# A change to a kernel

A Trainium2 kernel in Tile for eight cores. Each change is traced through the code before it is run; then its result is given, and at the end why.

## The inputs

From the reference program:

~~~python
D_MODEL = 1024
BATCH = 1
SEQ = 1024
DEPTH = 2
CHUNK = 64
N_A_LAYERS = DEPTH // 2
N_B_LAYERS = DEPTH - N_A_LAYERS
HEAD_DIM = 64
MEM_TOKENS = 256
MEM_HEADS = 4
MEM_WIDTH = MEM_HEADS * HEAD_DIM
MIX_WIDTH = D_MODEL
LRU_WIDTH = MIX_WIDTH - MEM_WIDTH
RG_BLOCKS = 8
RG_BLOCK_WIDTH = LRU_WIDTH // RG_BLOCKS
CONV_WIDTH = 4
RG_C = 8.0
SWA_HEADS = LRU_WIDTH // HEAD_DIM
SWA_KV_HEADS = 4
SWA_GROUP = SWA_HEADS // SWA_KV_HEADS
SWA_Q_WIDTH = SWA_HEADS * HEAD_DIM
SWA_KV_WIDTH = SWA_KV_HEADS * HEAD_DIM
WINDOW = 128
WINDOW_CHUNKS = WINDOW // CHUNK
BAND = WINDOW_CHUNKS * CHUNK
D_FF = 4 * D_MODEL
N_BUCKETS = 32
MAX_DISTANCE = 128
EPS = 1e-6
NEG_INF = -1e30
kernel_name = 'yoco_rglru_swa_sink_hybrid'
~~~

The reference program's inputs, by name, type and shape, before any split over the cores:

~~~text
x: bfloat16 [1, 1024, 1024]
mem: bfloat16 [1, 256, 1024]
mem_norm_g: bfloat16 [1024]
mix_norm_g: bfloat16 [2, 1024]
mlp_norm_g: bfloat16 [2, 1024]
w_mem_kv: bfloat16 [2, 1024, 512]
w_out: bfloat16 [2, 1024, 1024]
w1: bfloat16 [2, 1024, 4096]
w2: bfloat16 [2, 4096, 1024]
a_w_in: bfloat16 [1, 1024, 1792]
a_conv_w: bfloat16 [1, 4, 768]
a_conv_b: bfloat16 [1, 768]
a_gx_w: bfloat16 [1, 8, 96, 96]
a_gx_b: bfloat16 [1, 768]
a_ga_w: bfloat16 [1, 8, 96, 96]
a_ga_b: bfloat16 [1, 768]
a_lambda: bfloat16 [1, 768]
kv_norm_g: bfloat16 [1024]
w_kv_shared: bfloat16 [1024, 512]
b_w_in: bfloat16 [1, 1024, 1024]
b_sinks: bfloat16 [1, 12]
rel_bias: bfloat16 [32, 12]
final_norm_g: bfloat16 [1024]
~~~

## The kernel

This version passes the check below. Parts that the changes do not touch are left out, as marked.

~~~python
import numpy as np
from concourse import mybir, bass
from concourse.libnrt import PhysicalAddress, get_dma_mask_from_physical, logical_to_physical_core_id
from concourse.masks import make_identity
BF = mybir.dt.bfloat16
F16 = mybir.dt.float16
F32 = mybir.dt.float32
AF = mybir.ActivationFunctionType
ALU = mybir.AluOpType
AX = mybir.AxisListType
ENG = mybir.EngineType
D = 1024
EPS = 1e-6
FI = 256.0
def input_shard_spec():
    return {
        "w1": (None, None, "hbm"),
        "w2": (None, "hbm", None),
        "w_mem_kv": ("core_a", None, ("core_b", "hbm")),
    }
def _buckets(rel):
    n = -rel
    half = 16
    ret = (n < 0).astype(np.int32) * half
    n = np.abs(n)
    large = 8 + (np.log(np.maximum(n, 1) / 8) / np.log(128 / 8) * 8).astype(np.int32)
    large = np.minimum(large, half - 1)
    return ret + np.where(n < 8, n, large)
def _phys(arm, r):
    lg = arm.logical
    return logical_to_physical_core_id(lg - lg % 8 + r, arm.node_id_4, trn_type="TRN2")
def _mask(arm, a, b):
    return get_dma_mask_from_physical(_phys(arm, a), _phys(arm, b))
def _send(cc, arm, dst, src, sem, target):
    pr = _phys(arm, target)
    pa = PhysicalAddress.from_phys(pr)
    m = get_dma_mask_from_physical(arm.pa.phys, pr)
    cc.remote_dma(dst, src, remote_sem=sem, pid=pa.pnc, routing_id=pa.rid, dma_engine_mask=m)
def _inc(arm, a, b):
    return bin(_mask(arm, a, b)).count("1")
def kernel(tc, ins, outs):
    nc = tc.nc
    V, S, T, G, SP = nc.vector, nc.scalar, nc.tensor, nc.gpsimd, nc.sync
# ... lines 44 to 50 left out
    bk = _buckets(np.arange(191) - 127)
# ... lines 52 to 54 left out
    fd = nc.dram_tensor("fbias", [12, 192], BF)
    gath = nc.dram_tensor("gath", [8, 128, 1024], BF)
    with tc.sbuf_pool(name="c", bufs=1) as cp, tc.sbuf_pool(name="w", bufs=1) as wp, \
         tc.sbuf_pool(name="b", bufs=6) as bp, tc.sbuf_pool(name="m", bufs=1) as mp, \
         tc.psum_pool(name="ps", bufs=4) as pp, tc.psum_pool(name="acc", bufs=4) as ap_:
        def ps(shape, dt=F32):
            return pp.tile(shape, dt, name="ps", tag="ps")
        def acc(shape=(128, 4, 128)):
            return [ap_.tile(list(shape), F32, name="acc", tag="acc") for _ in range(2)]
        def big(shape, dt=F32, name="big"):
            return bp.tile(shape, dt, name=name, tag="big")
        ident = cp.tile([128, 128], F16, name="ident")
        identb = cp.tile([128, 128], BF, name="identb")
        identS = cp.tile([128, 128], F16, name="identS")
        onesb = cp.tile([128, 128], BF, name="onesb")
        jm = cp.tile([128, 128], BF, name="jm")
        swp = cp.tile([128, 128], F16, name="swp")
        dumm = cp.tile([1, 8], F32, name="dumm")
        kvs = cp.tile([128, 256], F16, name="kvs")
        kvg = cp.tile([128, 8, 256], F16, name="kvg")
        pk = cp.tile([128, 12], F32, name="pk")
        pkg = cp.tile([128, 8, 12], F32, name="pkg")
        hown = cp.tile([128, 9, 128], F16, name="hown")
        hoth = cp.tile([128, 9, 128], F16, name="hoth")
        psend = cp.tile([128, 1024], F16, name="psend")
        precv = cp.tile([128, 1024], F16, name="precv")
        ksend = cp.tile([128, 2, 64], F16, name="ksend")
        kh = cp.tile([128, 2, 64], F16, name="kh")
        vown = cp.tile([128, 256], F16, name="vown")
        vb0 = cp.tile([128, 256], F16, name="vb0")
        xown = cp.tile([128, 1024], BF, name="xown", tag="xown")
        xhal = big([3, 1024], BF, name="xhal")
        mt = cp.tile([128, 16], F32, name="mt")
        gr16 = cp.tile([16, 128], BF, name="gr16")
        gr = cp.tile([32, 128], BF, name="gr")
        cw30 = cp.tile([30, 128], BF, name="cw30")
        xrT = cp.tile([128, 6, 131], F16, name="xrT", tag="xrT")
        xcT = cp.tile([128, 6, 128], F16, name="xcT")
        dg = cp.tile([128, 6, 4, 128], BF, name="dg", tag="dg")
        gw = cp.tile([128, 2, 3, 2, 384], BF, name="gw", tag="gw")
        brow = cp.tile([6, 3, 128], BF, name="brow")
        bsel = cp.tile([6, 6, 128], BF, name="bsel")
        onesf = cp.tile([128, 128], F32, name="onesf")
        dgr = mp.tile([128, 128], F32, name="dgr", tag="KT")
        dgh = mp.tile([3, 4], F32, name="dgh")
        st0 = mp.tile([128, 2], F32, name="st0")
        memt = big([128, 2, 1024], BF, name="memt")
        rb = cp.tile([32, 12], BF, name="rb")
        skb = cp.tile([128, 12], BF, name="skb")
        ohf = cp.tile([32, 192], F32, name="ohf")
        ohs = cp.tile([32, 192], BF, name="ohs")
        fsb = cp.tile([12, 192], BF, name="fsb")
        wm = wp.tile([128, 8, 128], BF, name="wm")
        win = wp.tile([128, 8, 1792], BF, name="win", tag="win")
        wo = wp.tile([128, 8, 1024], BF, name="wo", tag="wo")
        gT = cp.tile([128, 48], F32, name="gT")
        gmix0, gmix1, gmem, gmlp0, gmlp1, gkv = (gT[:, 8 * i:8 * i + 8] for i in range(6))
        cwT = cp.tile([128, 30], F32, name="cwT")
        AA = cp.tile([128, 6, 9], F32, name="AA")
        HH = cp.tile([128, 6, 9], F32, name="HH")
        zz = cp.tile([128, 128], F32, name="zz")
        cs = cp.tile([128, 6], F32, name="cs")
        sk8 = cp.tile([128, 12], F32, name="sk8")
        g1 = cp.tile([128, 16], F32, name="g1")
        aw = ins["a_w_in"][0].rearrange("(k p) c -> p k c", p=128)
        def table(func):
            S.activation(dumm[:, 4:5], dumm[:, 0:1], func)
        hist = []
        def sync_dep(inst, on, why):
            tc.add_manual_dep(inst.ins, on.ins.name, mybir.DependencyInfo(mybir.DependencyClass.Sync, mybir.DependencyReason.DATA), reason=why)
        def wdma(out, in_, depth=3, after=None):
            i = SP.dma_start(out=out, in_=in_)
            if len(hist) >= depth:
                sync_dep(i, hist[-depth], "bounded prefetch")
            if after is not None:
                sync_dep(i, after, "prefetch window")
            hist.append(i)
            return i
        def load_w1(l, qs, first=None):
            out = []
            for q in qs:
                t = wp.tile([128, 8, 512], BF, name="w1", tag=f"w1{q}")
                src = ins["w1"][l].rearrange("(k p) c -> p k c", p=128)
                for h in range(2):
                    wdma(t[:, :, h * 256:h * 256 + 256], src[:, :, q * 512 + h * 256:q * 512 + h * 256 + 256], after=first)
                    first = None
                out.append(t)
            return out
        def load_w2(l):
            out = []
            for q in range(4):
                t = wp.tile([128, 4, 1024], BF, name="w2", tag=f"w2{q}")
                for h in range(2):
                    r0_ = q * 512 + h * 256
                    wdma(t[:, 2 * h:2 * h + 2, :], ins["w2"][l, r0_:r0_ + 256, :].rearrange("(k p) c -> p k c", p=128))
                out.append(t)
            return out
        def transp(xn, idn, dt):
            t = ps([128, 8, 128], dt)
            for k in range(8):
                T.transpose(t[:, k, :], xn[:, k * 128:(k + 1) * 128], idn[:])
            return t
        def evac_g(dst, src, g, k0=0, n=8, dve=5):
            w = src.shape[2]
            V.tensor_tensor(dst[:, k0:k0 + dve, :], src[:, 0:dve, :], g[:, k0:k0 + dve].unsqueeze(2).to_broadcast([128, dve, w]), ALU.mult)
            for i in range(dve, n):
                S.activation(dst[:, k0 + i, :], src[:, i, :], AF.Copy, scale=g[:, k0 + i:k0 + i + 1])
        def evac_T(dst, A, g):
            for i in range(2):
                evac_g(dst, A[i], g, 4 * i, 4, 4)
        def rstd_bcast(sq, w, tag):
            t = ps([128, w])
            for k in range(8):
                T.matmul(t[:], lhsT=onesb[:], rhs=sq[:, k, :], start=(k == 0), stop=(k == 7))
            r = mp.tile([128, w], F32, name="rb_", tag=tag)
            S.activation(r[:], t[:], AF.Sqrt, scale=1.0 / D, bias=EPS)
            V.reciprocal(r[:], r[:])
            return r
        with tc.manual_schedule(), tc.collective(
# ... lines 174 to 185 left out
            def load_gate(j, wn, sel):
                src = ins[wn][0].rearrange("(g m) h k -> m h g k", g=2)
                for m, i, p0, p1, h0 in [((0, 0, 0, 96, 0), (1, 0, 96, 128, 0), (1, 1, 0, 64, 32), (2, 1, 64, 128, 0), (2, 2, 0, 32, 64), (3, 2, 32, 128, 0))[e] for e in sel]:
                    SP.dma_start(out=gw[p0:p1, j, i, :, 96 * m:96 * m + 96], in_=src[m, h0:h0 + p1 - p0, :, :])
            def load_bias(j, bn):
                SP.dma_start(out=brow[:, j, :], in_=ins[bn][0].rearrange("(n c) -> n c", c=128))
# ... lines 192 to 201 left out
            SP.dma_start(out=gr[24:32, :], in_=ins["kv_norm_g"].rearrange("(k p) -> k p", p=128))
            SP.dma_start(out=wm[:], in_=ins["w_mem_kv"][0].rearrange("(k p) c -> p k c", p=128))
            SP.dma_start(out=win[:, :, 1536:1792], in_=aw[:, :, 1536:1792])
            wdma(win[:, :, 0:384], aw[:, :, 0:384])
            wdma(win[:, :, 384:768], aw[:, :, 384:768])
            SP.dma_start(out=rb[:], in_=ins["rel_bias"][:, :])
            SP.dma_start(out=skb[:], in_=ins["b_sinks"][0:1, :].to_broadcast([128, 12]))
            SP.dma_start(out=ohf[:], in_=oh_d[:, :])
            def load_wo(h, **kw):
                wdma(wo[:, 2 * h:2 * h + 2, :], ins["w_out"][0, 256 * h:256 * h + 256, :].rearrange("(k p) c -> p k c", p=128), depth=2, **kw)
# ... lines 212 to 220 left out
            wps = ap_.tile([128, 512], F32, name="acc", tag="acc")
            def warm(n):
                for _ in range(n):
                    T.matmul(wps[:, 0:128], lhsT=identb[:], rhs=identb[:], start=True, stop=True)
# ... lines 225 to 234 left out
            hT0 = cp.tile([128, 8, 131], F16, name="hT0", tag="hT0")
# ... lines 236 to 253 left out
            def xr_bank(b0):
                t = ps([128, 3, 131])
                for kk in (range(4), range(4, 8)):
                    for i in range(3):
                        c = 768 + (b0 + i) * 128
                        for k in kk:
                            T.matmul(t[:, i, :], lhsT=win[:, k, c:c + 128], rhs=hT0[:, k, :], start=(k == 0 and i == 0), stop=(k == 7), skip_group_check=True)
                return t
# ... lines 262 to 265 left out
            r0 = mp.tile([128, 131], F32, name="r0", tag="KS")
# ... lines 267 to 271 left out
            h0n = mp.tile([128, 8, 128], F16, name="h0n", tag="h0n")
# ... lines 273 to 279 left out
            dgm = mp.tile([128, 2, 128], F16, name="dgm", tag="vm")
            ssm_ = mp.tile([128, 2], F32, name="ssm_")
# ... lines 282 to 285 left out
            H = [slice(0, 3), slice(3, 6)]
# ... lines 287 to 296 left out
            tx = mp.tile([128, 6, 128], F16, name="tx", tag="tx")
# ... lines 298 to 300 left out
            e2 = mp.tile([128, 6, 128], F16, name="e2", tag="e2")
            b = mp.tile([128, 6, 128], F16, name="b", tag="bb")
            hl = mp.tile([128, 6, 128], F16, name="hl", tag="hl")
            ac = mp.tile([128, 6, 128], F16, name="ac", tag="ac")
            gl = mp.tile([128, 6, 128], F16, name="gl", tag="gl")
            yh = mp.tile([128, 6, 128], F16, name="yh", tag="yh")
            ya = mp.tile([128, 6, 128], F16, name="ya", tag="ya")
            yc = mp.tile([128, 6, 128], F16, name="yc", tag="yc")
            def gates(j, hf):
                tg = ps([128, 3, 128])
                T.matmul(tg[:], lhsT=brow[:, 1 + j, :], rhs=bsel[:, H[hf], :], start=True, stop=False, skip_group_check=True)
                for o in range(3):
                    src = (0, 1) if o == 0 else (0, 1, 2) if o == 1 else (1, 2)
                    for i in src:
                        T.matmul(tg[:, o, :], lhsT=gw[:, j, i, hf, o * 128:o * 128 + 128], rhs=xcT[:, 3 * hf + i, :], start=False, stop=(i == src[-1]), skip_group_check=True)
                return tg
            zs = mp.tile([128, 6], F32, name="zs")
            tg0 = [gates(0, hf) for hf in range(2)]
            wmg = mp.tile([128, 8, 128], F16, name="wmg", tag="yc")
            tm = {}
            for i in range(2):
                for q in range(2):
                    t = tm[i, q] = ap_.tile([128, 4, 128], F32, name="acc", tag="acc")
                    for k in range(4):
                        T.matmul(t[:, k, :], lhsT=memt[:, i, (4 * q + k) * 128:(4 * q + k) * 128 + 128], rhs=dgm[:, i, :], start=True, stop=True, skip_group_check=True)
            for hf in range(2):
                sl = H[hf]
                S.activation(z[:, sl, :], tg0[hf][:], AF.Tanh, scale=0.5)
                V.scalar_tensor_tensor(z[:, sl, :], z[:, sl, :], 1.0, cs[:, sl].unsqueeze(2).to_broadcast([128, 3, 128]), ALU.add, ALU.mult)
            tg1 = [gates(1, hf) for hf in range(2)]
            t = ap_.tile([128, 32], BF, name="acc", tag="acc")
            T.transpose(t[:], gr[:], identb[0:32, 0:32])
            for hf in range(2):
                sl = H[hf]
                S.activation(v[:, sl, :], z[:, sl, :], AF.Tanh)
                S.activation(e2[:, sl, :], z[:, sl, :], AF.Exp, scale=2.0)
# ... lines 337 to 339 left out
            for i, q in ((0, 0), (0, 1), (1, 0), (1, 1)):
                V.tensor_copy(mnT[:, 4 * q:4 * q + 4, i * 128:(i + 1) * 128], tm[i, q][:])
# ... lines 342 to 344 left out
                if (i, q) == (0, 0):
                    V.tensor_copy(gT[:, 16:48], t[:])
                    G.tensor_tensor(wmg[:], wm[:], gmem.unsqueeze(2).to_broadcast([128, 8, 128]), ALU.mult)
            for hf in range(2):
                sl = H[hf]
                V.scalar_tensor_tensor(tx[:, sl, :], tx[:, sl, :], 1.0, xcT[:, sl, :], ALU.add, ALU.mult)
            V.tensor_reduce(zs[:], z[:], axis=AX.X, op=ALU.add)
# ... lines 352 to 356 left out
            tkv = ap_.tile([128, 256], F32, name="acc", tag="acc")
# ... lines 358 to 360 left out
            table(AF.Exp)
            inc1 = cc.remote_dma_broadcast_einops(kvg[:], kvs[:], remote_sem=s_kv, repeat="R p f -> S p R f")
            for hf in range(2):
# ... lines 364 to 374 left out
            qm = mp.tile([128, 2, 128], F16, name="qm", tag="qm")
            t = ps([128, 2, 128])
            for c in range(2):
                for k in range(8):
                    T.matmul(t[:, c, :], lhsT=win[:, k, 1536 + c * 128:1664 + c * 128], rhs=h0n[:, k, :], start=(k == 0), stop=(k == 7))
            S.copy(qm[:], t[:])
# ... lines 381 to 388 left out
            cc.wait_inc(s_kv, inc1, acquire=[kvg[:]])
# ... lines 390 to 395 left out
            def mem_values(l):
                vm = mp.tile([128, 2, 2, 128], F16, name="vm", tag="vm")
                t = ps([128, 2, 2, 128], F16)
                for i in range(2):
                    for c in range(2):
                        T.transpose(t[:, i, c, :], kvg[:, 4 * l + 2 + c, i * 128:(i + 1) * 128], ident[:])
                S.copy(vm[:], t[:])
                return vm
            def mem_scores(l, qm):
                sb = [ap_.tile([128, 2, 256], F32, name="acc", tag="acc") for _ in range(2)]
                for h in range(4):
                    o = 64 * (h % 2)
                    T.matmul(sb[h % 2][:, h // 2, :], lhsT=qm[o:o + 64, h // 2, :], rhs=kvg[o:o + 64, 4 * l + h // 2, :], start=True, stop=True)
                return sb
            def mem_soft(sb):
                mx = mp.tile([128, 2, 2], F32, name="mx", tag="mx")
                sm = mp.tile([128, 2, 2], F32, name="sm", tag="sm")
                pe = mp.tile([128, 4, 256], F16, name="pe", tag="h0n")
                for o in range(2):
                    V.tensor_reduce(mx[:, o, :], sb[o][:], axis=AX.X, op=ALU.max)
                    V.tensor_scalar(mx[:, o, :], mx[:, o, :], -0.125, None, ALU.mult)
                    for c in range(2):
                        h = 2 * c + o
                        S.activation(pe[:, h, :], sb[o][:, c, :], AF.Exp, scale=0.125, bias=mx[:, o, c:c + 1], accum_out=sm[:, o, c:c + 1])
                return pe, sm
            def mem_norm(pe, sm):
                for o in range(2):
                    V.reciprocal(sm[:, o, :], sm[:, o, :])
                    for c in range(2):
                        (G if o else V).tensor_scalar(pe[:, 2 * c + o, :], pe[:, 2 * c + o, :], sm[:, o, c:c + 1], None, ALU.mult)
            def mem_out(pe, vm, pool=None):
                pT = mp.tile([128, 4, 2, 128], F16, name="pT", tag="sq" if pool else "bb")
                for o in range(2):
                    t = pool.tile([128, 2, 2, 128], F16, name="acc", tag="acc") if pool else ps([128, 2, 2, 128], F16)
                    for c in range(2):
                        for i in range(2):
                            T.transpose(t[:, c, i, :], pe[:, 2 * c + o, i * 128:(i + 1) * 128], ident[:])
                    if o == 0:
                        S.copy(pT[:, 0:2], t[:])
                    else:
                        V.tensor_copy(pT[:, 2:4], t[:])
                ymT = mp.tile([128, 2, 128], F16, name="ymT", tag="ymT")
                t = ps([128, 2, 128])
                for q, h in enumerate((0, 2, 1, 3)):
                    o = 64 * (h % 2)
                    for i in range(2):
                        T.matmul(t[o:o + 64, h // 2, :], lhsT=vm[:, i, h // 2, o:o + 64], rhs=pT[:, q, i, :], start=(i == 0), stop=(i == 1), skip_group_check=True)
                S.copy(ymT[:], t[:])
                return ymT
            sb = mem_scores(0, qm)
            pe, sm = mem_soft(sb)
            table(AF.Gelu_apprx_tanh)
            for n in range(6):
                V.tensor_tensor_scan(ac[:, n, :], a[:, n, :], zz[:], 1.0, ALU.mult, ALU.add)
# ... lines 450 to 455 left out
            mem_norm(pe, sm)
            for hf in range(2):
                S.activation(gl[:, H[hf], :], tgt[hf][:], AF.Gelu_apprx_tanh)
# ... lines 459 to 462 left out
            A = acc()
            for d in range(8):
                T.matmul(A[d // 4][:, d % 4, :], lhsT=xown[:, d * 128:d * 128 + 128], rhs=identb[:], start=(d % 4 == 0), stop=False, skip_group_check=True)
            def w_out0(n, rhs, ds, stop=False):
                for d in ds:
                    T.matmul(A[d // 4][:, d % 4, :], lhsT=wo[:, n, d * 128:d * 128 + 128], rhs=rhs, start=False, stop=stop, skip_group_check=True)
            ymT = mem_out(pe, vm)
            table(AF.Sqrt)
            for n in range(3):
                w_out0(n, yh[:, n, :], range(8))
            for c in range(2):
                w_out0(6 + c, ymT[:, c, :], range(8))
            for i in range(2):
                for n in range(3, 6):
                    w_out0(n, yh[:, n, :], range(4 * i, 4 * i + 4), stop=(n == 5))
            def mlp(l, A, g, w1, w2, s_h, s_p, last):
                evac_T(hown, A, g)
                xh = mp.tile([128, 8, 128], F16, name="xh", tag=("tx", "e2")[l])
                sq = mp.tile([128, 8, 128], BF, name="sq", tag="sq")
                for i in range(2):
                    S.activation(sq[:, 4 * i:4 * i + 4, :], A[i][:], AF.Square)
                def up_q(src, q, ks, t=None):
                    if t is None:
                        t = ps([128, 4, 128])
                    for k in ks:
                        for i in range(4):
                            T.matmul(t[:, i, :], lhsT=w1[q][:, k, i * 128:(i + 1) * 128], rhs=src[:, k, :], start=(k == 0 and i == 0), stop=(k == 7), skip_group_check=True)
                    return t
                def relu_q(src, f, q, t):
                    rl = mp.tile([128, 4, 128], F16, name="rl", tag="rl", bufs=2)
                    S.activation(rl[:], t[:], AF.Relu, scale=0.25)
                    V.tensor_tensor(rl[:], rl[:], src[:, 8, :].unsqueeze(1).to_broadcast([128, 4, 128]), ALU.mult)
                    V.tensor_tensor(f[:, 4 * q:4 * q + 4, :], rl[:], rl[:], ALU.mult)
# ... lines 496 to 519 left out
                def down(f, B, i, js=range(16)):
                    for j in js:
                        if last:
                            T.matmul(B[i][:].rearrange("p a b -> p (a b)"), lhsT=f[:, j, :], rhs=w2[j // 4][:, j % 4, i * 512:i * 512 + 512],
                                     start=(f is foth and j == 0), stop=(f is foth and j == 15), skip_group_check=True)
                        else:
                            for d in range(4):
                                c = (4 * i + d) * 128
                                T.matmul(B[i][:, d, :], lhsT=w2[j // 4][:, j % 4, c:c + 128], rhs=f[:, j, :],
                                         start=(f is foth and j == 0 and d == 0), stop=(f is foth and j == 15), skip_group_check=True)
                B = acc()
# ... lines 531 to 539 left out
                C = acc()
                def theirs(i):
                    T.matmul(C[i][:].rearrange("p a b -> p (a b)"), lhsT=ident[:], rhs=precv[:, i * 512:i * 512 + 512], start=False, stop=True, skip_group_check=True)
# ... lines 543 to 556 left out
            win1 = wp.tile([128, 8, 1536], BF, name="win1", tag="win")
# ... lines 558 to 561 left out
            wo1 = wp.tile([128, 8, 1024], BF, name="wo1", tag="wo")
            for h in range(4):
                wdma(wo1[:, 2 * h:2 * h + 2, :], ins["w_out"][1, 256 * h:256 * h + 256, :].rearrange("(k p) c -> p k c", p=128))
            A = mlp(0, A, gmlp0, w1, w2, s_h0, s_p0, False)
            SP.dma_start(out=fd[:, :], in_=fsb[:])
            tp = cp.tile([128, 12, 128], BF, name="tp", tag="gw")
            for h in range(2):
                SP.dma_start(out=tp[64 * h:64 * h + 64], in_=bass.AP(fd, 0, ap=[[1, 64], [192, 12], [1, 128]]))
            fng = cp.tile([128, 1024], BF, name="fng", tag="xrT")
            wdma(fng[:], ins["final_norm_g"].rearrange("(o d) -> o d", o=1).to_broadcast([128, 1024]))
            w1b = load_w1(1, range(4))
            w2b = load_w2(1)
# ... lines 574 to 577 left out
            hkv = mp.tile([128, 8, 128], F16, name="hkv", tag="hl")
            hT1 = mp.tile([128, 8, 128], F16, name="hT1", tag="ac")
            evac_T(hkv, A, g1[:, 0:8])
            sq = mp.tile([128, 8, 128], BF, name="sq", tag="sq")
# ... lines 582 to 584 left out
            x2h = mp.tile([128, 8, 128], F16, name="x2h", tag="bb")
            S.activation(x2h[:, 0:4, :], A[0][:], AF.Copy, scale=FI)
            KT = mp.tile([128, 2, 192], F16, name="KT", tag="KT")
            tk = ps([128, 2, 128])
            tv = ps([128, 256])
            for kk in (range(4), range(4, 8)):
                for k in kk:
                    for p in range(2):
                        T.matmul(tk[:, p, :], lhsT=win1[:, k, 1024 + p * 128:1152 + p * 128], rhs=hkv[:, k, :], start=(k == 0 and p == 0), stop=(k == 7), skip_group_check=True)
                for k in kk:
                    T.matmul(tv[:], lhsT=hkv[:, k, :], rhs=win1[:, k, 1280:1536], start=(k == 0), stop=(k == 7), skip_group_check=True)
            t = ps([128, 129])
            for k in range(8):
                T.matmul(t[:, 0:128], lhsT=onesb[:], rhs=sq[:, k, :], start=(k == 0), stop=(k == 7), skip_group_check=True)
            for k in range(8):
                T.matmul(t[:, 128:129], lhsT=sq[:, k, :], rhs=onesb[:, 0:1], start=(k == 0), stop=(k == 7), skip_group_check=True)
            r1 = mp.tile([128, 129], F32, name="r1", tag="rm")
# ... lines 602 to 605 left out
            def rb_(n):
                return r1[:, 0:128].unsqueeze(1).to_broadcast([128, n, 128])
            V.tensor_tensor(KT[:, :, 64:192], tk[:], rb_(2), ALU.mult)
            G.tensor_copy(ksend[:], KT[:, :, 128:192])
# ... lines 610 to 618 left out
            qm = mp.tile([128, 2, 128], F16, name="qm", tag="qm")
            qT = mp.tile([128, 6, 128], F16, name="qT", tag="ya")
            def q_bank(p):
                t = ps([128, 3, 128])
                for j in range(3):
                    for k in range(8):
                        T.matmul(t[:, j, :], lhsT=win1[:, k, (3 * p + j) * 128:(3 * p + j) * 128 + 128], rhs=hT1[:, k, :], start=(k == 0), stop=(k == 7))
                V.tensor_tensor(qT[:, 3 * p:3 * p + 3, :], t[:], rb_(3), ALU.mult)
# ... lines 627 to 638 left out
            KS = mp.tile([128, 2, 192], F16, name="KS", tag="KS")
            V.tensor_copy(KT[:, :, 0:64], kh[:])
            t = ps([128, 2, 192])
            T.matmul(t[:], lhsT=swp[:], rhs=KT[:], start=True, stop=True)
            V.tensor_copy(KS[:], t[:])
            PP = cp.tile([128, 2, 12, 128], F16, name="PP", tag="dg")
            P, PT = PP[:, 0], PP[:, 1]
            nm = mp.tile([128, 12], F32, name="nm")
            ssm = mp.tile([128, 12], F32, name="ssm")
            es = mp.tile([128, 12], F32, name="es")
            yT = mp.tile([128, 6, 128], F16, name="yT", tag="yc")
            def hsl(bk):
                h0 = (bk // 2) * 6 + bk % 2
                return h0, slice(h0, h0 + 5, 2)
            def swa_scores(bk):
                par = bk % 2
                h0, hs = hsl(bk)
                o = 64 * par
                sb = ps([128, 3, 128])
                T.matmul(sb[:], lhsT=jm[:], rhs=tp[:, hs, :], start=True, stop=False, skip_group_check=True)
                for j in range(3):
                    h = h0 + 2 * j
                    g = h // 3
                    kt = KT if g % 2 == par else KS
                    for c in range(2):
                        T.matmul(sb[64 * c:64 * c + 64, j, :], lhsT=qT[o:o + 64, h // 2, 64 * c:64 * c + 64], rhs=kt[o:o + 64, g // 2, 64 * c:64 * c + 128],
                                 start=False, stop=(j == 2), skip_group_check=True)
                return sb
            def swa_max(bk, sb):
                h0, hs = hsl(bk)
                V.tensor_reduce(nm[:, hs], sb[:], axis=AX.X, op=ALU.max)
                V.scalar_tensor_tensor(nm[:, hs], nm[:, hs], -0.125, sk8[:, hs], ALU.mult, ALU.min)
                G.tensor_tensor(es[:, hs], nm[:, hs], sk8[:, hs], ALU.subtract)
            def swa_exp(bk, sb):
                h0, hs = hsl(bk)
                for j in range(3):
                    h = h0 + 2 * j
                    S.activation(P[:, h, :], sb[:, j, :], AF.Exp, scale=0.125, bias=nm[:, h:h + 1], accum_out=ssm[:, h:h + 1])
                S.activation(es[:, hs], es[:, hs], AF.Exp)
            def swa_norm(bk):
                h0, hs = hsl(bk)
                V.tensor_tensor(ssm[:, hs], ssm[:, hs], es[:, hs], ALU.add)
                V.reciprocal(ssm[:, hs], ssm[:, hs])
                for j in range(3):
                    h = h0 + 2 * j
                    V.tensor_scalar(P[:, h, :], P[:, h, :], ssm[:, h:h + 1], None, ALU.mult)
            def swa_trans(bk):
                h0, hs = hsl(bk)
                t = ps([128, 3, 128], F16)
                for j in range(3):
                    T.transpose(t[:, j, :], P[:, h0 + 2 * j, :], ident[:])
                (S.copy if bk % 2 else V.tensor_copy)(PT[:, hs, :], t[:])
            def swa_pv(p):
                t = ps([128, 3, 128])
                for g in (2 * p, 2 * p + 1):
                    for c in range(2):
                        vv = vb0 if c == 0 else vown
                        for h, n in ((3 * g, 2), (3 * g + 1, 1)):
                            o = 64 * (h % 2)
                            j = h // 2 - 3 * p
                            T.matmul(t[o:o + 64, j:j + n, 64 * c:64 * c + 64], lhsT=vv[:, 64 * g:64 * g + 64], rhs=PT[:, h:h + 2 * n - 1:2, 64 * c:64 * c + 64],
                                     start=True, stop=True, skip_group_check=True)
                if p == 0:
                    V.tensor_copy(yT[:, 0:3, :], t[:])
                else:
                    V.tensor_copy(yT[:, 3:6, :], t[:])
            s0 = swa_scores(0)
            s1 = swa_scores(1)
            swa_max(0, s0)
            swa_exp(0, s0)
            swa_max(1, s1)
            swa_exp(1, s1)
            mem_norm(pe, sm)
            s2 = swa_scores(2)
            swa_norm(0)
            swa_max(2, s2)
            swa_exp(2, s2)
            s3 = swa_scores(3)
            swa_norm(1)
            swa_max(3, s3)
            swa_trans(0)
            swa_exp(3, s3)
            ymT = mem_out(pe, vm1[0], ap_)
# ... lines 722 to 724 left out
            A = acc()
            for i in range(2):
                T.matmul(A[i][:], lhsT=ident[:], rhs=x2h[:, 4 * i:4 * i + 4, :], start=True, stop=False, skip_group_check=True)
            swa_trans(2)
            swa_norm(3)
            for n, y in ((6, ymT[:, 0, :]), (7, ymT[:, 1, :]), (0, yT[:, 0, :]), (1, yT[:, 1, :]), (2, yT[:, 2, :])):
                for d in range(8):
                    T.matmul(A[d // 4][:, d % 4, :], lhsT=wo1[:, n, d * 128:d * 128 + 128], rhs=y, start=False, stop=False, skip_group_check=True)
                if n == 1:
                    swa_trans(3)
                    table(AF.Sqrt)
            swa_pv(1)
            for i in range(2):
                for n in range(3, 6):
                    for d in range(4):
                        c = (4 * i + d) * 128
                        T.matmul(A[i][:, d, :], lhsT=wo1[:, n, c:c + 128], rhs=yT[:, n, :], start=False, stop=(n == 5), skip_group_check=True)
            A = mlp(1, A, gmlp1, w1b, w2b, s_h1, s_p1, True)
            oown = cp.tile([128, 1024], BF, name="oown", tag="xown")
            fs = mp.tile([128, 4], F32, name="fs")
            fj = mp.tile([128, 512], F16, name="fj", tag="tx")
            xg = big([128, 512], F32, name="xg")
            F = [A[i][:].rearrange("p a b -> p (a b)") for i in range(2)]
# ... lines 748 to 768 left out
~~~

## The check

Each version is built for the chip and then run in the instruction-level simulator with its race detector on. The run must end, and the outputs must be finite and agree with the reference within bounds. A version can fail by a data race, a semaphore race, a deadlock, NaN or inf, wrong values, a read of memory that it has not written, or a refusal by the build. The simulator fills memory that was never written with NaN and refuses most reads of bytes that still belong to an earlier tile. Tile gives a tile its slot at its first write; tiles of one tag take their slots in the order in which the code first writes them, while other ready work may be reordered; a deadlock over slots is found when the kernel is built. The race detector takes semaphore waits and drains, with what follows from them, as order. Queue order serves between TensorE's matmuls and transposes, except in the row-tile case below; on another engine it does not order a compute instruction's write after an earlier compute instruction's read, whatever the distance. It also counts as data races, when nothing orders them, two engines on one PSUM bank and 32-partition quadrant, reads included; two matmuls from different row tiles of one tiling mode into one bank and quadrant; and two Pool instructions in which different Q7 cores both read or both write the same 16 partitions, the cores being counted from each operand's start partition. A wait on an engine's compute instruction covers its earlier compute instructions. Most reads of SBUF or PSUM bytes last written under another tensor's name are refused, padding included.

## Change 1, to the kernel above

~~~diff
--- before.py
+++ after.py
@@ -201,9 +201,9 @@
             SP.dma_start(out=gr[8:24, :], in_=ins["mlp_norm_g"].rearrange("l (k p) -> (l k) p", p=128))
             SP.dma_start(out=gr[24:32, :], in_=ins["kv_norm_g"].rearrange("(k p) -> k p", p=128))
             SP.dma_start(out=wm[:], in_=ins["w_mem_kv"][0].rearrange("(k p) c -> p k c", p=128))
-            SP.dma_start(out=win[:, :, 1536:1792], in_=aw[:, :, 1536:1792])
             wdma(win[:, :, 0:384], aw[:, :, 0:384])
             wdma(win[:, :, 384:768], aw[:, :, 384:768])
+            SP.dma_start(out=win[:, :, 1536:1792], in_=aw[:, :, 1536:1792])
             SP.dma_start(out=rb[:], in_=ins["rel_bias"][:, :])
             SP.dma_start(out=skb[:], in_=ins["b_sinks"][0:1, :].to_broadcast([128, 12]))
             SP.dma_start(out=ohf[:], in_=oh_d[:, :])
@@ -327,9 +327,11 @@
                 sl = H[hf]
                 S.activation(z[:, sl, :], tg0[hf][:], AF.Tanh, scale=0.5)
                 V.scalar_tensor_tensor(z[:, sl, :], z[:, sl, :], 1.0, cs[:, sl].unsqueeze(2).to_broadcast([128, 3, 128]), ALU.add, ALU.mult)
-            tg1 = [gates(1, hf) for hf in range(2)]
             t = ap_.tile([128, 32], BF, name="acc", tag="acc")
             T.transpose(t[:], gr[:], identb[0:32, 0:32])
+            tg1 = [gates(1, hf) for hf in range(2)]
+            V.tensor_copy(gT[:, 16:48], t[:])
+            G.tensor_tensor(wmg[:], wm[:], gmem.unsqueeze(2).to_broadcast([128, 8, 128]), ALU.mult)
             for hf in range(2):
                 sl = H[hf]
                 S.activation(v[:, sl, :], z[:, sl, :], AF.Tanh)
@@ -338,17 +340,12 @@
             for hf in range(2):
                 S.activation(a[:, H[hf], :], z[:, H[hf], :], AF.Exp)
             for i, q in ((0, 0), (0, 1), (1, 0), (1, 1)):
+                if (i, q) == (0, 1):
+                    V.tensor_reduce(zs[:], z[:], axis=AX.X, op=ALU.add)
                 V.tensor_copy(mnT[:, 4 * q:4 * q + 4, i * 128:(i + 1) * 128], tm[i, q][:])
                 if q:
                     sl = H[i]
                     V.scalar_tensor_tensor(v[:, sl, :], e2[:, sl, :], 1.0, v[:, sl, :], ALU.add, ALU.mult)
-                if (i, q) == (0, 0):
-                    V.tensor_copy(gT[:, 16:48], t[:])
-                    G.tensor_tensor(wmg[:], wm[:], gmem.unsqueeze(2).to_broadcast([128, 8, 128]), ALU.mult)
-            for hf in range(2):
-                sl = H[hf]
-                V.scalar_tensor_tensor(tx[:, sl, :], tx[:, sl, :], 1.0, xcT[:, sl, :], ALU.add, ALU.mult)
-            V.tensor_reduce(zs[:], z[:], axis=AX.X, op=ALU.add)
             S.activation(pk[:, 0:6], zs[:], AF.Exp)
             table(AF.Sqrt)
             for i in range(2):
@@ -358,8 +355,11 @@
             for k in range(8):
                 T.matmul(tkv[:], lhsT=wmg[:, k, :], rhs=mnT[:, k, :], start=(k == 0), stop=(k == 7))
             S.copy(kvs[:], tkv[:])
-            table(AF.Exp)
+            table(AF.Gelu_apprx_tanh)
             inc1 = cc.remote_dma_broadcast_einops(kvg[:], kvs[:], remote_sem=s_kv, repeat="R p f -> S p R f")
+            for hf in range(2):
+                sl = H[hf]
+                V.scalar_tensor_tensor(tx[:, sl, :], tx[:, sl, :], 1.0, xcT[:, sl, :], ALU.add, ALU.mult)
             for hf in range(2):
                 sl = H[hf]
                 V.tensor_tensor(b[:, sl, :], e2[:, sl, :], tx[:, sl, :], ALU.mult)
@@ -372,20 +372,23 @@
             load_wo(3)
             w1 = load_w1(0, range(4))
             w2 = load_w2(0)
+            tgt = []
+            for hf in range(2):
+                t = ps([128, 3, 128])
+                for i in range(3):
+                    c = (hf * 3 + i) * 128
+                    for k in range(8):
+                        T.matmul(t[:, i, :], lhsT=win[:, k, c:c + 128], rhs=h0n[:, k, :], start=(k == 0), stop=(k == 7))
+                tgt.append(t)
+            for hf in range(2):
+                S.activation(gl[:, H[hf], :], tgt[hf][:], AF.Gelu_apprx_tanh)
             qm = mp.tile([128, 2, 128], F16, name="qm", tag="qm")
             t = ps([128, 2, 128])
             for c in range(2):
                 for k in range(8):
                     T.matmul(t[:, c, :], lhsT=win[:, k, 1536 + c * 128:1664 + c * 128], rhs=h0n[:, k, :], start=(k == 0), stop=(k == 7))
             S.copy(qm[:], t[:])
-            tgt = []
-            for hf in range(2):
-                t = ps([128, 3, 128])
-                for i in range(3):
-                    c = (hf * 3 + i) * 128
-                    for k in range(8):
-                        T.matmul(t[:, i, :], lhsT=win[:, k, c:c + 128], rhs=h0n[:, k, :], start=(k == 0), stop=(k == 7))
-                tgt.append(t)
+            table(AF.Exp)
             cc.wait_inc(s_kv, inc1, acquire=[kvg[:]])
             cc.wait_inc(s_rg, inc, acquire=[pkg[:]])
             V.tensor_scalar(g1[:, 0:8], gkv, FI, None, ALU.mult)
@@ -418,63 +421,61 @@
                         h = 2 * c + o
                         S.activation(pe[:, h, :], sb[o][:, c, :], AF.Exp, scale=0.125, bias=mx[:, o, c:c + 1], accum_out=sm[:, o, c:c + 1])
                 return pe, sm
-            def mem_norm(pe, sm):
-                for o in range(2):
-                    V.reciprocal(sm[:, o, :], sm[:, o, :])
-                    for c in range(2):
-                        (G if o else V).tensor_scalar(pe[:, 2 * c + o, :], pe[:, 2 * c + o, :], sm[:, o, c:c + 1], None, ALU.mult)
-            def mem_out(pe, vm, pool=None):
-                pT = mp.tile([128, 4, 2, 128], F16, name="pT", tag="sq" if pool else "bb")
-                for o in range(2):
-                    t = pool.tile([128, 2, 2, 128], F16, name="acc", tag="acc") if pool else ps([128, 2, 2, 128], F16)
-                    for c in range(2):
-                        for i in range(2):
-                            T.transpose(t[:, c, i, :], pe[:, 2 * c + o, i * 128:(i + 1) * 128], ident[:])
-                    if o == 0:
-                        S.copy(pT[:, 0:2], t[:])
-                    else:
-                        V.tensor_copy(pT[:, 2:4], t[:])
+            def mem_norm(pe, sm, o):
+                V.reciprocal(sm[:, o, :], sm[:, o, :])
+                for c in range(2):
+                    V.tensor_scalar(pe[:, 2 * c + o, :], pe[:, 2 * c + o, :], sm[:, o, c:c + 1], None, ALU.mult)
+            def mem_T(pe, pT, o, pool, eng):
+                t = pool.tile([128, 2, 2, 128], F16, name="acc", tag="acc") if pool else ps([128, 2, 2, 128], F16)
+                for c in range(2):
+                    for i in range(2):
+                        T.transpose(t[:, c, i, :], pe[:, 2 * c + o, i * 128:(i + 1) * 128], ident[:])
+                eng(pT[:, 2 * o:2 * o + 2], t[:])
+            def mem_pv(pT, vm, pool):
                 ymT = mp.tile([128, 2, 128], F16, name="ymT", tag="ymT")
-                t = ps([128, 2, 128])
+                t = pool.tile([128, 2, 128], F32, name="acc", tag="acc") if pool else ps([128, 2, 128])
                 for q, h in enumerate((0, 2, 1, 3)):
                     o = 64 * (h % 2)
                     for i in range(2):
                         T.matmul(t[o:o + 64, h // 2, :], lhsT=vm[:, i, h // 2, o:o + 64], rhs=pT[:, q, i, :], start=(i == 0), stop=(i == 1), skip_group_check=True)
-                S.copy(ymT[:], t[:])
-                return ymT
+                return ymT, t
+            for n in range(6):
+                V.tensor_tensor_scan(ac[:, n, :], a[:, n, :], zz[:], 1.0, ALU.mult, ALU.add)
             sb = mem_scores(0, qm)
             pe, sm = mem_soft(sb)
-            table(AF.Gelu_apprx_tanh)
-            for n in range(6):
-                V.tensor_tensor_scan(ac[:, n, :], a[:, n, :], zz[:], 1.0, ALU.mult, ALU.add)
             vm = mem_values(0)
             m8 = mt[:, 0:8].unsqueeze(1).to_broadcast([128, 6, 8])
             V.scalar_tensor_tensor(AA[:, :, 1:9], pkg[:, :, 0:6].rearrange("p r n -> p n r"), -1.0, m8, ALU.add, ALU.mult)
             V.tensor_tensor(HH[:, :, 1:9], pkg[:, :, 6:12].rearrange("p r n -> p n r"), m8, ALU.mult)
             V.tensor_scalar(AA[:, :, 1:9], AA[:, :, 1:9], 1.0, None, ALU.add)
             V.tensor_tensor_scan(HH[:].rearrange("p n s -> p (n s)"), AA[:].rearrange("p n s -> p (n s)"), HH[:].rearrange("p n s -> p (n s)"), 0.0, ALU.mult, ALU.add)
-            mem_norm(pe, sm)
-            for hf in range(2):
-                S.activation(gl[:, H[hf], :], tgt[hf][:], AF.Gelu_apprx_tanh)
+            A = acc()
+            for d in range(8):
+                T.matmul(A[d // 4][:, d % 4, :], lhsT=xown[:, d * 128:d * 128 + 128], rhs=identb[:], start=(d % 4 == 0), stop=False, skip_group_check=True)
+            def warm2(n):
+                t = ps([128, 128])
+                for _ in range(n):
+                    T.matmul(t[:], lhsT=identb[:], rhs=identb[:], start=True, stop=True)
+            def w_out0(n, rhs, ds, stop=False):
+                for d in ds:
+                    T.matmul(A[d // 4][:, d % 4, :], lhsT=wo[:, n, d * 128:d * 128 + 128], rhs=rhs, start=False, stop=stop, skip_group_check=True)
+            warm2(14)
+            pT = mp.tile([128, 4, 2, 128], F16, name="pT", tag="bb")
             for hf in range(2):
                 for n in range(3 * hf, 3 * hf + 3):
                     V.scalar_tensor_tensor(ya[:, n, :], ac[:, n, :], HH[:, n, 8:9], hl[:, n, :], ALU.mult, ALU.add)
                 V.tensor_tensor(yh[:, H[hf], :], ya[:, H[hf], :], gl[:, H[hf], :], ALU.mult)
-            A = acc()
-            for d in range(8):
-                T.matmul(A[d // 4][:, d % 4, :], lhsT=xown[:, d * 128:d * 128 + 128], rhs=identb[:], start=(d % 4 == 0), stop=False, skip_group_check=True)
-            def w_out0(n, rhs, ds, stop=False):
-                for d in ds:
-                    T.matmul(A[d // 4][:, d % 4, :], lhsT=wo[:, n, d * 128:d * 128 + 128], rhs=rhs, start=False, stop=stop, skip_group_check=True)
-            ymT = mem_out(pe, vm)
+                mem_norm(pe, sm, hf)
+                for n in range(3 * hf, 3 * hf + 3):
+                    w_out0(n, yh[:, n, :], range(8))
+                mem_T(pe, pT, hf, None, (S.copy, V.tensor_copy)[hf])
+            ymT, t = mem_pv(pT, vm, None)
+            S.copy(ymT[:], t[:])
             table(AF.Sqrt)
-            for n in range(3):
-                w_out0(n, yh[:, n, :], range(8))
-            for c in range(2):
-                w_out0(6 + c, ymT[:, c, :], range(8))
-            for i in range(2):
-                for n in range(3, 6):
-                    w_out0(n, yh[:, n, :], range(4 * i, 4 * i + 4), stop=(n == 5))
+            warm2(6)
+            for i in range(2):
+                for c in range(2):
+                    w_out0(6 + c, ymT[:, c, :], range(4 * i, 4 * i + 4), stop=(c == 1))
             def mlp(l, A, g, w1, w2, s_h, s_p, last):
                 evac_T(hown, A, g)
                 xh = mp.tile([128, 8, 128], F16, name="xh", tag=("tx", "e2")[l])
@@ -517,6 +518,9 @@
                     t = ps([12, 192])
                     T.matmul(t[:], lhsT=rb[:], rhs=ohs[:], start=True, stop=True)
                     V.tensor_copy(fsb[:], t[:])
+                    load_bias_table()
+                    for h in range(4):
+                        wdma(wo1[:, 2 * h:2 * h + 2, :], ins["w_out"][1, 256 * h:256 * h + 256, :].rearrange("(k p) c -> p k c", p=128))
                 def down(f, B, i, js=range(16)):
                     for j in js:
                         if last:
@@ -559,18 +563,15 @@
                 c0, c1 = ((1024, 1536), (0, 512), (512, 1024))[h]
                 src = ins["w_kv_shared"] if h == 0 else ins["b_w_in"][0][:, c0:c1]
                 wdma(win1[:, :, c0:c1], src.rearrange("(k p) c -> p k c", p=128))
+            tp = cp.tile([128, 12, 128], BF, name="tp", tag="gw")
             wo1 = wp.tile([128, 8, 1024], BF, name="wo1", tag="wo")
-            for h in range(4):
-                wdma(wo1[:, 2 * h:2 * h + 2, :], ins["w_out"][1, 256 * h:256 * h + 256, :].rearrange("(k p) c -> p k c", p=128))
+            def load_bias_table():
+                SP.dma_start(out=fd[:, :], in_=fsb[:])
+                for h in range(2):
+                    SP.dma_start(out=tp[64 * h:64 * h + 64], in_=bass.AP(fd, 0, ap=[[1, 64], [192, 12], [1, 128]]))
             A = mlp(0, A, gmlp0, w1, w2, s_h0, s_p0, False)
-            SP.dma_start(out=fd[:, :], in_=fsb[:])
-            tp = cp.tile([128, 12, 128], BF, name="tp", tag="gw")
-            for h in range(2):
-                SP.dma_start(out=tp[64 * h:64 * h + 64], in_=bass.AP(fd, 0, ap=[[1, 64], [192, 12], [1, 128]]))
             fng = cp.tile([128, 1024], BF, name="fng", tag="xrT")
             wdma(fng[:], ins["final_norm_g"].rearrange("(o d) -> o d", o=1).to_broadcast([128, 1024]))
-            w1b = load_w1(1, range(4))
-            w2b = load_w2(1)
             G.memset(jm[:], 0.0)
             G.affine_select(out=jm[:, 0:64], in_=jm[:, 0:64], compare_op=ALU.not_equal, fill=1.0, base=-63, pattern=[[1, 64]], channel_multiplier=1)
             G.affine_select(out=jm[:, 64:128], in_=jm[:, 64:128], compare_op=ALU.not_equal, fill=1.0, base=64 - 191, pattern=[[1, 64]], channel_multiplier=1)
@@ -587,17 +588,26 @@
             KT = mp.tile([128, 2, 192], F16, name="KT", tag="KT")
             tk = ps([128, 2, 128])
             tv = ps([128, 256])
-            for kk in (range(4), range(4, 8)):
-                for k in kk:
+            def kproj(ks):
+                for k in ks:
                     for p in range(2):
                         T.matmul(tk[:, p, :], lhsT=win1[:, k, 1024 + p * 128:1152 + p * 128], rhs=hkv[:, k, :], start=(k == 0 and p == 0), stop=(k == 7), skip_group_check=True)
-                for k in kk:
+            def vproj(ks):
+                for k in ks:
                     T.matmul(tv[:], lhsT=hkv[:, k, :], rhs=win1[:, k, 1280:1536], start=(k == 0), stop=(k == 7), skip_group_check=True)
+            kproj(range(4))
+            vproj(range(4))
             t = ps([128, 129])
-            for k in range(8):
-                T.matmul(t[:, 0:128], lhsT=onesb[:], rhs=sq[:, k, :], start=(k == 0), stop=(k == 7), skip_group_check=True)
-            for k in range(8):
-                T.matmul(t[:, 128:129], lhsT=sq[:, k, :], rhs=onesb[:, 0:1], start=(k == 0), stop=(k == 7), skip_group_check=True)
+            for k in range(4):
+                T.matmul(t[:, 0:128], lhsT=onesb[:], rhs=sq[:, k, :], start=(k == 0), stop=False, skip_group_check=True)
+            for k in range(4):
+                T.matmul(t[:, 128:129], lhsT=sq[:, k, :], rhs=onesb[:, 0:1], start=False, stop=False, skip_group_check=True)
+            kproj(range(4, 8))
+            for k in range(4, 8):
+                T.matmul(t[:, 0:128], lhsT=onesb[:], rhs=sq[:, k, :], start=False, stop=(k == 7), skip_group_check=True)
+            for k in range(4, 8):
+                T.matmul(t[:, 128:129], lhsT=sq[:, k, :], rhs=onesb[:, 0:1], start=False, stop=(k == 7), skip_group_check=True)
+            vproj(range(4, 8))
             r1 = mp.tile([128, 129], F32, name="r1", tag="rm")
             S.activation(r1[:], t[:], AF.Sqrt, scale=1.0 / D, bias=EPS)
             table(AF.Exp)
@@ -606,7 +616,7 @@
             def rb_(n):
                 return r1[:, 0:128].unsqueeze(1).to_broadcast([128, n, 128])
             V.tensor_tensor(KT[:, :, 64:192], tk[:], rb_(2), ALU.mult)
-            G.tensor_copy(ksend[:], KT[:, :, 128:192])
+            ksi = G.tensor_copy(ksend[:], KT[:, :, 128:192])
             S.activation(vown[:], tv[:], AF.Copy, scale=rc)
             S.activation(x2h[:, 4:8, :], A[1][:], AF.Copy, scale=FI)
             for arm in tc.SwitchCoreId([ENG.Pool], n=256):
@@ -616,6 +626,8 @@
                     _send(cc, arm, vb0[0:64, :], vown[64:128, :], s_hal, rk + 1)
                 if rk > 0:
                     cc.wait_inc(s_hal, 2 * _inc(arm, rk - 1, rk), acquire=[kh[:], vb0[:]])
+            w1b = load_w1(1, range(4), first=ksi)
+            w2b = load_w2(1)
             qm = mp.tile([128, 2, 128], F16, name="qm", tag="qm")
             qT = mp.tile([128, 6, 128], F16, name="qT", tag="ya")
             def q_bank(p):
@@ -637,10 +649,14 @@
             T.matmul(t[64:128, :], lhsT=ident[0:64, 0:64], rhs=vown[0:64, :], start=True, stop=True)
             S.copy(vb0[64:128, :], t[64:128, :])
             KS = mp.tile([128, 2, 192], F16, name="KS", tag="KS")
+            pT = mp.tile([128, 4, 2, 128], F16, name="pT", tag="sq")
+            mem_norm(pe, sm, 0)
             V.tensor_copy(KT[:, :, 0:64], kh[:])
+            warm2(8)
             t = ps([128, 2, 192])
             T.matmul(t[:], lhsT=swp[:], rhs=KT[:], start=True, stop=True)
             V.tensor_copy(KS[:], t[:])
+            mem_norm(pe, sm, 1)
             PP = cp.tile([128, 2, 12, 128], F16, name="PP", tag="dg")
             P, PT = PP[:, 0], PP[:, 1]
             nm = mp.tile([128, 12], F32, name="nm")
@@ -687,7 +703,7 @@
                 t = ps([128, 3, 128], F16)
                 for j in range(3):
                     T.transpose(t[:, j, :], P[:, h0 + 2 * j, :], ident[:])
-                (S.copy if bk % 2 else V.tensor_copy)(PT[:, hs, :], t[:])
+                (S.copy if bk > 1 else V.tensor_copy)(PT[:, hs, :], t[:])
             def swa_pv(p):
                 t = ps([128, 3, 128])
                 for g in (2 * p, 2 * p + 1):
@@ -702,43 +718,46 @@
                     V.tensor_copy(yT[:, 0:3, :], t[:])
                 else:
                     V.tensor_copy(yT[:, 3:6, :], t[:])
-            s0 = swa_scores(0)
-            s1 = swa_scores(1)
-            swa_max(0, s0)
-            swa_exp(0, s0)
-            swa_max(1, s1)
-            swa_exp(1, s1)
-            mem_norm(pe, sm)
-            s2 = swa_scores(2)
+            sc = [swa_scores(i) for i in range(2)]
+            swa_max(0, sc[0])
+            swa_exp(0, sc[0])
+            swa_max(1, sc[1])
+            swa_exp(1, sc[1])
+            mem_T(pe, pT, 0, ap_, S.copy)
+            sc.append(swa_scores(2))
+            swa_max(2, sc[2])
+            swa_exp(2, sc[2])
+            mem_T(pe, pT, 1, ap_, V.tensor_copy)
+            sc.append(swa_scores(3))
             swa_norm(0)
-            swa_max(2, s2)
-            swa_exp(2, s2)
-            s3 = swa_scores(3)
+            swa_max(3, sc[3])
+            swa_exp(3, sc[3])
+            ymT, t = mem_pv(pT, vm1[0], ap_)
+            S.copy(ymT[:], t[:])
+            table(AF.Sqrt)
+            A = acc()
+            for i in range(2):
+                T.matmul(A[i][:], lhsT=ident[:], rhs=x2h[:, 4 * i:4 * i + 4, :], start=True, stop=False, skip_group_check=True)
+            def w_out1(n, y, ds, stop=False):
+                for d in ds:
+                    T.matmul(A[d // 4][:, d % 4, :], lhsT=wo1[:, n, d * 128:d * 128 + 128], rhs=y, start=False, stop=stop, skip_group_check=True)
+            warm2(6)
+            swa_trans(0)
             swa_norm(1)
-            swa_max(3, s3)
-            swa_trans(0)
-            swa_exp(3, s3)
-            ymT = mem_out(pe, vm1[0], ap_)
+            w_out1(6, ymT[:, 0, :], range(8))
+            w_out1(7, ymT[:, 1, :], range(8))
             swa_trans(1)
             swa_norm(2)
             swa_pv(0)
-            A = acc()
-            for i in range(2):
-                T.matmul(A[i][:], lhsT=ident[:], rhs=x2h[:, 4 * i:4 * i + 4, :], start=True, stop=False, skip_group_check=True)
             swa_trans(2)
             swa_norm(3)
-            for n, y in ((6, ymT[:, 0, :]), (7, ymT[:, 1, :]), (0, yT[:, 0, :]), (1, yT[:, 1, :]), (2, yT[:, 2, :])):
-                for d in range(8):
-                    T.matmul(A[d // 4][:, d % 4, :], lhsT=wo1[:, n, d * 128:d * 128 + 128], rhs=y, start=False, stop=False, skip_group_check=True)
-                if n == 1:
-                    swa_trans(3)
-                    table(AF.Sqrt)
+            for n in range(3):
+                w_out1(n, yT[:, n, :], range(8))
+            swa_trans(3)
             swa_pv(1)
             for i in range(2):
                 for n in range(3, 6):
-                    for d in range(4):
-                        c = (4 * i + d) * 128
-                        T.matmul(A[i][:, d, :], lhsT=wo1[:, n, c:c + 128], rhs=yT[:, n, :], start=False, stop=(n == 5), skip_group_check=True)
+                    w_out1(n, yT[:, n, :], range(4 * i, 4 * i + 4), stop=(n == 5))
             A = mlp(1, A, gmlp1, w1b, w2b, s_h1, s_p1, True)
             oown = cp.tile([128, 1024], BF, name="oown", tag="xown")
             fs = mp.tile([128, 4], F32, name="fs")
~~~

### Trace

1. Hunks in order.
 a. The `win[:, :, 1536:1792]` load moves behind two `wdma` loads on the SP queue.
 b. The transpose of `gr` into `t` (tag "acc") moves ahead of `tg1`. `V.tensor_copy(gT[:, 16:48], t[:])` and the Pool product into `wmg` now stand before the `mnT` loop.
 c. In that loop the `zs` reduction enters at trip (0, 1), the gT copy leaves, and the `tx` update moves later.
 d. The Gelu table loads after `kvs`; `tx` follows the broadcast.
 e. `tgt` and `gl` move ahead of `qm`; `table(AF.Exp)` follows.
 f. Memory attention is split into `mem_norm(o)`, `mem_T`, `mem_pv`; `warm2` is new (tag "ps"); `w_out0` is reordered; `pT` has tag "bb".
 g. `load_bias_table` and the `wo1` loads run from inside `mlp`; `tp` is created earlier.
 h. `w1b` and `w2b` load after the halo send, gated by `ksi`.
 i. The K, V and norm matmuls are interleaved; the column-128 group loses its own start.
 j. Layer 1 attention is reordered, with `pT` under "sq".

2. Hunk a. Do the readers of columns 1536:1792 still see loaded data? The reads are the `qm` matmuls, `lhsT=win[:, k, 1536 + c * 128:1664 + c * 128]`. The load still precedes them in the code and writes the same tile, so the tracked dependency supplies the wait.

3. Hunk b, slots. The pool is `tc.psum_pool(name="acc", bufs=4)`. The loop `for i in range(2): for q in range(2): t = tm[i, q] = ap_.tile([128, 4, 128], F32, ...)` makes four tiles. Each holds 4*128*4 = 2048 bytes per partition, one bank. First writes: tm[0,0], tm[0,1], tm[1,0], tm[1,1]. Together they take all four slots, wps having let go of its own so that the fourth could be written.
 The next tile of the tag is `t = ap_.tile([128, 32], BF, name="acc", tag="acc")`, first written by `T.transpose(t[:], gr[:], identb[0:32, 0:32])`. A slot for it requires one of the tm tiles to be released.

4. When is a tm tile released? Its last reader is `V.tensor_copy(mnT[:, 4 * q:4 * q + 4, i * 128:(i + 1) * 128], tm[i, q][:])`. No printed line reads tm elsewhere. The earliest release is therefore the trip (0, 0) copy on VectorE.
 Before the change, VectorE's code order was: mnT copy of tm[0,0], then `if (i, q) == (0, 0): V.tensor_copy(gT[:, 16:48], t[:])`. The transpose waited on TensorE, VectorE freed a bank, the transpose ran, and the gT copy followed. The order closed without a cycle.

5. The same place after the change, with VectorE's order written out: two z updates, `V.tensor_copy(gT[:, 16:48], t[:])`, then trip (0, 0) `V.tensor_copy(mnT..., tm[0, 0][:])`, then the reduction and trip (0, 1).
 - The gT copy needs the transpose of `t`.
 - The transpose needs a bank of tag "acc".
 - All four banks belong to tm until a mnT copy has run.
 - The first mnT copy stands behind the gT copy on VectorE.
 This is a ring: gT copy, transpose, bank, mnT copy, gT copy.

6. Can a bank be free some other way? Could `wps` hold a fifth slot, or one tm tile be unwritten? The pool has four slots, and every tm tile receives sixteen-column-block work before this: four matmuls each, placed before the z loop. Line 337 is left out; lines 338 and 339 are the `a` exponentials. It is one line after the gT copy in the new code, so even a tm reader there would not precede the gT copy on VectorE.
 A second way out would be VectorE taking the mnT copy first, since tm[0,0] is ready. The body sits in `with tc.manual_schedule()`, whose name says that the written order is kept, and VectorE is a strict in-order queue by the Trainium skill's TensorE page. The Trainium skill does not say how that mode treats ready work, so this escape stays a doubt, not a closure.

7. The TensorE side of the ring. Behind the transpose stand `tg1`, both `gates(1, hf)` calls, and later the `tkv` matmuls. Nothing of these frees an "acc" bank. ScalarE's tanh and exp work on z does not touch tm. So no other engine breaks the ring.

8. Hunk c. Does the `zs` reduction still precede its reader? It stands in trip (0, 1), and `S.activation(pk[:, 0:6], zs[:], AF.Exp)` comes after the loop. Its input z is complete. Moving `tx` still leaves it before `V.tensor_tensor(b[:, sl, :], e2[:, sl, :], tx[:, sl, :], ALU.mult)`, its reader.

9. Hunks d and e. Gelu is loaded before `gl`, and `table(AF.Exp)` precedes `mem_soft`. The tgt pair takes two "ps" banks, read by the two `gl` activations, and `qm` takes a third. `pe` (tag "h0n") replaces h0n after the last `tgt` and `qm` reads, which are earlier in code.

10. Hunk f. `pT` (tag "bb") follows `b`; its first write is in `mem_T`, after the recurrence has consumed `b`. Halves `pT[:, 0:2]` and `pT[:, 2:4]` are both written before `mem_pv` reads q = 0 to 3. `sb` (two acc tiles) and `A` (two) fill four banks; `sb` is freed by the exponentials, and `mem_pv` with pool None uses "ps". `warm2` writes a bank that nobody reads, from TensorE alone, so its release needs no other engine. For A, bank i gets its stop at `c == 1`, after all yh terms.

11. Hunk g. `tp` under "gw" replaces gate weights last read by `gates`. `load_bias_table` stands after `V.tensor_copy(fsb[:], t[:])`, so fsb has a writer first. `wo1` and `tp` exist before `mlp(0, ...)` is called. The condition around those lines in mlp is partly left out and is not guessed.

12. Hunk h. `w1b` is called after `ksi` exists, and the tags w1q pass on after mlp 0's reads. The first DMA waits on one Pool copy, which depends on KT and not on w1b; no cycle.

13. Hunk i. Does dropping start on `t[:, 128:129]` spoil it? The k = 0 matmul into `t[:, 0:128]` starts and clears the whole bank's written-bits. Column 128 then has a clear bit, so its first matmul overwrites and the next seven add. Both column groups stay disjoint, as the Trainium skill's PSUM page permits for one start per bank.

14. Hunk j. Four score tiles take four "ps" banks; `warm2(6)` needs one back. `swa_exp(0, sc[0])` and `swa_max(0, sc[0])` are the last readers and are already issued. The acc sequence mem_T 0, mem_T 1, mem_pv, then A's two is released by `S.copy` and `V.tensor_copy` placed ahead of the next need. `swa_pv(0)` follows transposes 0 and 1, and `swa_pv(1)` follows 2 and 3. The "sq" pT follows the norm matmuls that read sq.

15. Weighing. Only steps 3 to 7 leave a fault: five tiles of a four-bank tag, with the fifth's reader placed on VectorE ahead of the first release. It does not depend on timing if VectorE keeps its written order, and it would be met when the slots are assigned. The forecast is a slot deadlock found by the build; the remaining doubt is whether the builder lifts the ready mnT copy over the gT copy.

Verdict before the run: it deadlocks (chance of passing: 24 in 100).

### Result

The version deadlocked.

~~~text
concourse.bass_interp.DeadlockException: Deadlock detected!
Tile acc_446 (needed by I-447, InstMatmult from kernel.py::331) is waiting for a slot of tag 'acc' (without tag= or offset=, a tile's tag is its name) of pool 'acc' (bufs=4); all of that tag's slots are held by acc_422, acc_427, acc_432, acc_437.
If the tiles on a line above must be live at the same time, raise bufs= for their tag or give some of them another tag.
Core 0, ins I-449, InstMatmult from kernel.py::311 deadlocked waiting for instruction I-447, InstMatmult from kernel.py::331 to start in instruction I-449
Core 0, ins I-450, InstMatmult from kernel.py::315 deadlocked waiting for instruction I-449, InstMatmult from kernel.py::311 to start in instruction I-450
Core 0, ins I-451, InstMatmult from kernel.py::315 deadlocked waiting for instruction I-450, InstMatmult from kernel.py::315 to start in instruction I-451
Core 0, ins I-451, InstMatmult from kernel.py::315 deadlocked waiting for instruction I-449, InstMatmult from kernel.py::311 to start in instruction I-451
Core 0, ins I-452, InstMatmult from kernel.py::315 deadlocked waiting for instruction I-451, InstMatmult from kernel.py::315 to start in instruction I-452
Core 0, ins I-454, InstMatmult from kernel.py::315 deadlocked waiting for instruction I-449, InstMatmult from kernels/tile_own_b
~~~

## Trying a fix

Steps 3 to 5 found this fault. In the message, kernel.py::331 (I-447) is the transpose into acc_446; acc_422, acc_427, acc_432 and acc_437 are the four `tm` tiles, and 311 and 315 are the matmuls of `gates` queued behind it. The message is cut. A bank from `ps` breaks the ring and keeps the early copy.

~~~diff
--- before.py
+++ after.py
@@ -328,5 +328,5 @@
                 S.activation(z[:, sl, :], tg0[hf][:], AF.Tanh, scale=0.5)
                 V.scalar_tensor_tensor(z[:, sl, :], z[:, sl, :], 1.0, cs[:, sl].unsqueeze(2).to_broadcast([128, 3, 128]), ALU.add, ALU.mult)
-            t = ap_.tile([128, 32], BF, name="acc", tag="acc")
+            t = ps([128, 32], BF)
             T.transpose(t[:], gr[:], identb[0:32, 0:32])
             tg1 = [gates(1, hf) for hf in range(2)]
~~~

The transpose no longer needs a bank that only a later VectorE copy frees. In `ps` it stands between two `tg0` and two `tg1` tiles, five for four banks; the `tg0` readers on ScalarE and the gT copy come earlier than any need of the fifth, so a bank returns. Readers of older `ps` tiles in left-out lines likely precede it too. The risk is a later fault in the large reordering that the first one hid. Chance of passing: 80 in 100.

The patched version passed the check.

The run confirms that the deadlock is gone and that the check finds no other fault in the patched version, which was not run on a chip. The patch cures the ring and keeps the early gT copy and Pool product. It gives up slack in `ps`: the second `tg1` tile now needs a bank back from the four tiles before it. The forecast's word on readers of older `ps` tiles guessed at left-out lines. It was wrong to place the gT copy before the need of the fifth tile: in the code that copy stands after both `tg1` tiles. It is the ScalarE readers of `tg0` that give the first bank back, since on VectorE the gT copy stands behind the two z updates, which need those reads.

## Why change 1 failed

The deciding rule is that a tile beyond its tag's slots waits for a release, and that under a fixed schedule that release must not stand behind the tile's own reader on one in-order engine. It comes from the code and the message. Before the change the gT copy stood under `if (i, q) == (0, 0):`, after the copy that frees `tm[0, 0]`, so the wait of the transpose could end.

On a chip. The build stops while the instructions are being ordered, so no program exists and nothing reaches a chip.

The trace in hindsight. Steps 3 to 5 decided it, and they hold.

Step 6 is false in "It is one line after the gT copy": five lines stand between, the Pool product, `for hf`, `sl`, `v` and `e2`. The conclusion there survives, since the left-out line still follows the gT copy. Its "sixteen-column-block work" is wrong too: each tm tile receives four 128-column blocks, sixteen over the four tiles.

Step 6 left open whether a ready mnT copy could overtake; the deadlock settles that it did not. That order had been read in part from the name `manual_schedule`. Step 3's release of wps rests on left-out lines; the message's four holders agree with it. Step 11 left the condition inside mlp unseen. The patched version passed with the rest of the change in it, so no fault that the check finds was hidden behind the ring.

To carry over. When a copy out of a PSUM tile is moved earlier on its engine under a fixed schedule, count the tag's live tiles and check that the copy does not come before the read, on the same engine, that frees the slot its tile needs.
